# A change to a kernel

A Trainium2 kernel in Tile. Each change is traced through the code before it is run; then its result is given, and at the end why.

## The inputs

From the reference program:

~~~python
D_MODEL = 2048
BATCH = 1
SEQ = 1024
DEPTH = 1
ATTN_HEAD_DIM = 64
ATTN_WIDTH = D_MODEL // 2
ATTN_HEADS = ATTN_WIDTH // ATTN_HEAD_DIM
ATTN_KV_HEADS = ATTN_HEADS // 4
ATTN_GROUP = ATTN_HEADS // ATTN_KV_HEADS
ATTN_KV_COLS = ATTN_KV_HEADS * ATTN_HEAD_DIM
WINDOW = 128
BLOCK = 128
HALO = -(-WINDOW // BLOCK)
N_BUCKETS = 32
MAX_DISTANCE = 128
RET_WIDTH = D_MODEL - ATTN_WIDTH
RET_HEADS = 8
RET_VAL_DIM = RET_WIDTH // RET_HEADS
RET_KEY_DIM = RET_VAL_DIM // 2
RET_QK_COLS = RET_HEADS * RET_KEY_DIM
CHUNK = 128
ROPE_BASE = 10000.0
MIX_WIDTH = ATTN_WIDTH + RET_WIDTH
SPLIT_SIZES = (ATTN_WIDTH, ATTN_KV_COLS, ATTN_KV_COLS, ATTN_WIDTH,
               RET_QK_COLS, RET_QK_COLS, RET_WIDTH, RET_WIDTH)
IN_WIDTH = sum(SPLIT_SIZES)
EPS = 1e-6
kernel_name = 'hymba_swa_retention_block'
_drawn_inputs = setup_inputs
def setup_inputs(seed: int = 0) -> dict:
    key = jax.random.key(seed)
    ks = jax.random.split(key, 12)
    f32 = jnp.float32
    x = jax.random.normal(ks[0], (BATCH, SEQ, D_MODEL), f32)
    norm_w = 1.0 + 0.02 * jax.random.normal(ks[1], (DEPTH, D_MODEL), f32)
    w_in = jax.random.normal(ks[2], (DEPTH, D_MODEL, IN_WIDTH), f32) * D_MODEL ** -0.5
    attn_sink = 0.5 * jax.random.normal(ks[3], (DEPTH, ATTN_HEADS), f32)
    rel_bias = 0.1 * jax.random.normal(ks[4], (N_BUCKETS, ATTN_HEADS), f32)
    attn_out_norm_w = 1.0 + 0.02 * jax.random.normal(ks[5], (DEPTH, ATTN_WIDTH), f32)
    scales = jnp.log(2.0 ** (5.0 + jnp.arange(RET_HEADS, dtype=f32)) - 1.0)
    ret_decay_fwd = scales[None] + 0.05 * jax.random.normal(ks[6], (DEPTH, RET_HEADS), f32)
    ret_decay_bwd = scales[None] + 0.05 * jax.random.normal(ks[7], (DEPTH, RET_HEADS), f32)
    ret_gn_w = 1.0 + 0.02 * jax.random.normal(ks[8], (DEPTH, RET_WIDTH), f32)
    w_out = jax.random.normal(ks[9], (DEPTH, MIX_WIDTH, D_MODEL), f32) * MIX_WIDTH ** -0.5
    final_norm_w = 1.0 + 0.02 * jax.random.normal(ks[10], (D_MODEL,), f32)
    return {'x': x, 'norm_w': norm_w, 'w_in': w_in, 'attn_sink': attn_sink,
            'rel_bias': rel_bias, 'attn_out_norm_w': attn_out_norm_w,
            'ret_decay_fwd': ret_decay_fwd, 'ret_decay_bwd': ret_decay_bwd,
            'ret_gn_w': ret_gn_w, 'w_out': w_out, 'final_norm_w': final_norm_w}
def setup_inputs(seed=0):
    import zlib
    import numpy as np
    out = dict(_drawn_inputs(seed))
    spreads = {}
    factors = {'attn_sink': 8.0, 'attn_out_norm_w': 7.398, 'ret_gn_w': 8.0, 'final_norm_w': 2.863}
    for name, (base, spread) in spreads.items():
        noise = np.random.default_rng([zlib.crc32(name.encode()), seed]).standard_normal(out[name].shape)
        drawn = base * np.exp(spread * noise) if base else spread * noise
        out[name] = __import__('jax').numpy.asarray(drawn.astype(out[name].dtype))
    for name, factor in factors.items():
        out[name] = (out[name] * factor).astype(out[name].dtype)
    return out
~~~

## The kernel

This version passes the check below. Parts that the changes do not touch are left out, as marked.

~~~python
from collections import deque
from contextlib import ExitStack
import concourse.bass as bass
import concourse.tile as tile
from concourse import mybir
from concourse._compat import with_exitstack
from concourse.masks import make_identity
F32 = mybir.dt.float32
F32R = mybir.dt.float32r
AF = mybir.ActivationFunctionType
ALU = mybir.AluOpType
PSUM = bass.MemoryType.PSUM
DRAM = bass.MemoryType.DRAM
S, D, E = 1024, 2048, 5632
NK = D // 128
NT = S // 128
EPS = 1e-6
ATT, RET = 0, 1024
STD = [("ka", 0), ("va", 0), ("qa", 0), ("qa", 1), ("qa", 2), ("qa", 3)]
FAST = []
for _p in range(4):
    FAST += [("qk", _p), ("vr", _p)]
    FAST += [("ga", 2 * _p), ("ga", 2 * _p + 1)] if _p < 2 else []
FAST += [("gr", _p) for _p in range(4)]
NS, NF = len(STD), len(FAST)
W_STD = 8 * NS
@with_exitstack
def hybrid_block(ctx: ExitStack, tc: tile.TileContext, a: dict, out: bass.AP):
    nc = tc.nc
    V, A, G, T, SP = nc.vector, nc.scalar, nc.gpsimd, nc.tensor, nc.sync
    dram = ctx.enter_context(tc.tile_pool(name="dram", bufs=1, space=DRAM))
    gd = dram.tile([2048, S], F32, name="gd")
    md = dram.tile([2048, S], F32, name="md")
    mpd = dram.tile([8, 128, 2, S], F32, name="mpd")
    kd = dram.tile([256, S], F32, name="kd")
    vd = dram.tile([4, 128, 8, 64], F32, name="vd")
    br = dram.tile([16, 512], F32, name="br")
    bd = dram.tile([16, 128, 512], F32, name="bd")
    dd = dram.tile([8, 128, 128], F32, name="dd")
    qdd = dram.tile([4, 128, 2, 128], F32, name="qdd")
    rbd = dram.tile([128, S], F32, name="rbd")
    qsd = dram.tile([8, 2, 128, S], F32, name="qsd")
    cd = dram.tile([2, 28, 128, S], F32, name="cd")
    yd = dram.tile([NF, 4, 128, 512], F32, name="yd")
    rqk = dram.tile([4, 2, 128, S], F32, name="rqk")
    vrd = dram.tile([4, 128, 8, 256], F32, name="vrd")
    cp = ctx.enter_context(tc.tile_pool(name="const", bufs=1))
    hp = ctx.enter_context(tc.tile_pool(name="h", bufs=1))
    wp = ctx.enter_context(tc.tile_pool(name="w", bufs=1))
    com = ctx.enter_context(tc.tile_pool(name="com", bufs=1))
    ps = ctx.enter_context(tc.tile_pool(name="ps", bufs=1, space=PSUM))
    ph_ctx = ctx.enter_context(ExitStack())
    stp = ph_ctx.enter_context(tc.tile_pool(name="start", bufs=1))
    hT = hp.tile([128, 28, 1024], F32R, name="hT")
    ident = cp.tile([128, 128], F32, name="ident")
    nw = cp.tile([128, NK], F32, name="nw")
    ew = cp.tile([128, 16], F32, name="ew")
    nsink = cp.tile([128, 16], F32, name="nsink")
    sink = cp.tile([128, 16], F32, name="sink")
    kdec = cp.tile([128, 16], F32, name="kdec")
    cdec = cp.tile([128, 16], F32, name="cdec")
    rcol = cp.tile([128, 8], F32, name="rcol")
    mhalf = cp.tile([128, 8], F32, name="mhalf")
    ones = cp.tile([128, 2], F32, name="ones")
    cnt = [0]
    phase = [stp]
    def nm(p):
        cnt[0] += 1
        return f"{p}{cnt[0]}"
    pend, given, serial = deque(), {}, {}
    def out_of(pool, shape, dt, tag, bufs):
        n = given[tag] = given.get(tag, -1) + 1
        last = max((k for k, x in enumerate(pend) if x[2][0] == tag and x[2][1] <= n - bufs), default=-1)
        for _ in range(last + 1):
            pend.popleft()[1]()
        t = pool.tile(shape, dt, tag=tag, name=nm(tag + "_"), bufs=bufs)
        serial[t.name] = (tag, n)
        return t
    def store(dst, src, t, then=None, delay=5):
        def go():
            SP.dma_start(dst, src)
            if then is not None:
                then()
        pend.append((pt[0] + delay, go, serial[t.name]))
    def flush(everything=False):
        while pend and (everything or pend[0][0] <= pt[0]):
            pend.popleft()[1]()
    def t2(dt=F32):
        return out_of(com, [128, 512], dt, "t2", 6)
    def et_(tag):
        return out_of(com, [128, 512], F32, tag, 2 if tag == "e12" else 1)
    def rt(dt):
        return wp.tile([128, 512], dt, tag="r", name=nm("r"), bufs=8)
    def wpair(i):
        return tuple(wp.tile([128, 512], F32R, tag=t, name=nm(t), bufs=3) for t in ("wh", "wl"))
    def small(k, tag, bufs=1):
        return phase[0].tile([128, k], F32, tag=tag, name=nm(tag), bufs=bufs)
    def psum(tag, bufs):
        return ps.tile([128, 512], F32, tag=tag, name=nm("ps" + tag), bufs=bufs)
    def pS():
        return psum("S", 2)
    def pT():
        return psum("T", 1)
    def pO():
        return psum("O", 1)
    def pM():
        return [psum("Ma", 2), psum("Ma", 2), psum("Mb", 2), psum("Mb", 2)]
    def tt(eng, o, x, y, op):
        eng.tensor_tensor(o, x, y, op)
    def stt(eng, o, x, s, y, op0, op1):
        eng.scalar_tensor_tensor(o, x, s, y, op0, op1)
    def split(o_hi, o_lo, x, eng=None):
        A.copy(o_hi, x)
        tt(eng or V, o_lo, x, o_hi.bitcast(F32), ALU.subtract)
    def rsqrt_small(v, k, tag, bufs=1):
        y = small(k, tag + "y", bufs)
        t = small(k, tag + "t", bufs)
        tt(G, y, v, mhalf[:, :k], ALU.pow)
        tt(V, t, v, y, ALU.mult)
        tt(V, t, t, y, ALU.mult)
        V.tensor_scalar(t, t, -0.5, 1.5, ALU.mult, ALU.add)
        return y, t
    def col_to_rows(col, dst):
        for h in range(2):
            p = pS()
            for i in range(4):
                c = 4 * h + i
                T.matmul(
                    p[:, 128 * i : 128 * i + 128],
                    col[:, c : c + 1].to_broadcast([128, 128]),
                    ident,
                    start=(i == 0),
                    stop=True,
                    skip_group_check=True,
                )
            A.copy(dst[h], p)
    wraw, wsp = {}, {}
    n_w = [W_STD]
    def w_src(i):
        if i >= W_STD:
            return a["w_out"][(i - W_STD) % 64]
        u, j = divmod(i, 8)
        return a["w_in"][8 * u + (j + 7) % 8 if u == NS - 1 else i]
    def w_load(i):
        if i < n_w[0] and i not in wraw and i not in wsp:
            r = et_(("e11", "e21")[i % 2] if i < W_STD else ("e11", "e22", "e21", "e12")[i % 4])
            SP.dma_start(r, w_src(i))
            wraw[i] = r
    def w_split(i):
        if i < n_w[0] and i not in wsp:
            hi, lo = wpair(i)
            split(hi, lo, wraw.pop(i), G if i < W_STD else V)
            wsp[i] = (hi, lo)
# ... lines 154 to 173 left out
    def point():
        pt[0] += 1
        flush()
        if pt[0] >= due[0]:
            due[0] = max(due[0], pt[0] - 1) + pace[0]
            pump(jobs, 1)
        pump(post, 1)
        if pt[0] >= adue[0]:
            adue[0] = max(adue[0], pt[0] - 1) + apace[0]
            pump(aux, 1)
    def drain(queue, until):
        while until not in done:
            if not queue:
                flush(True)
                if until is None or until in done:
                    return
            g, _ = queue[0]
            try:
                queue[0] = (g, next(g))
            except StopIteration:
                queue.popleft()
    xraw, xrest = {}, {}
    def t4():
        return stp.tile([128, 1024], F32, tag="t4", name=nm("t4_"), bufs=5)
    def x_load(k):
        if k < NK:
            xraw[k] = t4()
            if k:
                SP.dma_start(xraw[k], a["xT"][k])
            else:
                for z in range(2):
                    SP.dma_start(xraw[k][:, 512 * z : 512 * z + 512], a["xT"][k][:, 512 * z : 512 * z + 512])
    def hx(k, part, c0, c1):
        if k < 14:
            return hT[:, 2 * k + part, c0:c1]
        z = c0 // 512
        return xrest[k, part, z][:, c0 - 512 * z : c1 - 512 * z]
# ... lines 211 to 227 left out
    def setup():
        make_identity(nc, ident)
        SP.dma_start(ew, a["ew"])
        sb = a["attn_sink"]
        SP.dma_start(sink, bass.AP(tensor=sb.tensor, offset=sb.offset, ap=[[0, 128], [1, 16]]))
        G.memset(mhalf, -0.5)
        V.tensor_scalar(ew, ew, 0.5, None, ALU.mult)
        V.tensor_scalar(nsink, sink, -1.0, None, ALU.mult)
        yield
# ... lines 237 to 249 left out
    def bias_copies(g):
        yield ready("rows")
        for h in range(4 * g, 4 * g + 4):
            r = t2()
            b0 = br[h : h + 1, 0:512]
            SP.dma_start(r, bass.AP(tensor=b0.tensor, offset=b0.offset, ap=[[0, 128], [1, 512]]))
            yield
            yield
            store(bd[h], r, r, (lambda: done.add(("bias", g))) if h % 4 == 3 else None, 1)
            yield
# ... lines 260 to 280 left out
        for _ in range(7):
# ... lines 282 to 345 left out
    def combine(ph):
        loaded = {}
        def load(j):
            loaded[j] = [t4() for _ in range(2)]
            for y in range(2):
                SP.dma_start(loaded[j][y], a["xT"][8 * ph + 4 * y + j])
# ... lines 352 to 355 left out
        for j in range(4):
            b = []
            for y in range(2):
                k = 8 * ph + 4 * y + j
                for z in range(2):
                    b.append(loaded[j][y][:, 512 * z : 512 * z + 512])
                    stt(V, b[-1], b[-1], nw[:, k : k + 1], rb[z], ALU.mult, ALU.mult)
            b11, b12, b21, b22 = b
            def row(p, t):
                c = out_of(stp, [128, 1024], F32R, "crow", 4)
                split(c[:, 0:512], c[:, 512:1024], t)
                last = (lambda: done.add(("built", ph))) if (j, p) == (3, 5) else None
                store(cd[ph, 4 * p + j], c.bitcast(F32), c, last)
            row(0, b11)
            yield
            tt(V, b11, b12, b11, ALU.subtract)
            row(3, b11)
            yield
            tt(V, b12, b22, b12, ALU.subtract)
            row(4, b12)
            yield
            tt(V, b11, b22, b11, ALU.subtract)
            row(2, b11)
            yield
            row(6, b22)
            yield
            row(1, b21)
            yield
            tt(V, b21, b21, b11, ALU.subtract)
            row(5, b21)
            if j + 2 < 4:
                load(j + 2)
            yield
    def k_post(tiles):
        while "rb" not in done:
            yield
        for b, t in enumerate(tiles):
            et, hf = b // 2, b % 2
            stt(V, t, t, 0.125, rb[hf], ALU.mult, ALU.mult)
            store(kd[128 * et : 128 * et + 128, 512 * hf : 512 * hf + 512], t, t)
            yield
    def q_post(i, tiles):
# ... lines 398 to 410 left out
    def attn_job(g):
        att = phase[0]
        def k4(dt):
            return att.tile([128, 1024], dt, tag="k4", name=nm("k4_"), bufs=3)
        kh, kl, vs = k4(F32R), k4(F32R), k4(F32R)
        bias, qj, P, PT, st = {}, {}, {}, {}, {}
        def load_bias(h):
            bias[h] = att.tile([128, 384], F32, tag="bias", name=nm("bias"), bufs=3)
            b0 = bd[4 * g + h : 4 * g + h + 1, 0:1, 127:128]
            SP.dma_start(bias[h], bass.AP(tensor=b0.tensor, offset=b0.offset, ap=[[511, 128], [1, 384]]))
        def q_load(b2):
            pr, n = divmod(2 * b2, 8)
            q = att.tile([128, 2, 256], F32R, tag="qj", name=nm("qj"), bufs=2)
            for part in range(2):
                src = qsd[2 * g + pr, part, :, 128 * n : 128 * n + 256]
                SP.dma_start(q[64 * part : 64 * part + 64].bitcast(F32), src.rearrange("(c d) t -> d c t", c=2))
            qj[b2] = q
# ... lines 428 to 431 left out
        for hf in range(2):
# ... lines 433 to 435 left out
            raws.append(kr)
        vr = t2()
        SP.dma_start(vr, vd[g].rearrange("p t d -> p (t d)"))
        yield
        for hf in range(2):
            split(kh[:, 512 * hf : 512 * hf + 512], kl[:, 512 * hf : 512 * hf + 512], raws[hf])
        vr3 = vr.rearrange("p (t d) -> p t d", d=64)
        vs3 = vs.rearrange("p (t d) -> p t d", d=128)
        A.copy(vs3[:, :, 0:64], vr3)
        tt(V, vs3[:, :, 64:128], vr3, vs3[:, :, 0:64].bitcast(F32), ALU.subtract)
        yield
        for t in range(32 + 8):
            if t < 32:
                b, c = divmod(t, 2)
                pr, n = divmod(b, 8)
                head = 4 * g + 2 * pr + c
                m0, m1 = max(n - 1, 0), min(n + 2, 8)
                W, k0 = 128 * (m1 - m0), 128 * (m0 - n + 1)
                q = qj[b // 2][:, c, 128 * (n % 2) : 128 * (n % 2) + 128]
# ... lines 455 to 460 left out
                x = att.tile([128, 388], F32, tag="P", name=nm("P"), bufs=5)
                V.tensor_copy(x[:, W : W + 1], nsink[:, head : head + 1])
                P[t] = x
                V.tensor_tensor_reduce(
                    x[:, :W], p[:, :W], bias[2 * pr + c][:, k0 : k0 + W], -1.0, nsink[:, head : head + 1],
                    ALU.add, ALU.min, nmx[:, c : c + 1],
                )
                A.activation(
                    x[:, : W + 1], x[:, : W + 1], AF.Exp, bias=nmx[:, c : c + 1], scale=-1.0, accum_out=sums[:, c : c + 1]
                )
                if c == 1:
                    V.reciprocal(sums, sums)
                    y = P[t - 1]
                    V.tensor_scalar(y[:, :W], y[:, :W], sums[:, 0:1], None, ALU.mult)
                    A.activation(x[:, :W], x[:, :W], AF.Copy, scale=sums[:, 1:2])
                if t in (4, 16):
                    load_bias(2 if t == 4 else 3)
                if t % 4 == 0 and t + 4 < 32:
                    q_load(t // 4 + 1)
            if t >= 6 and t % 2 == 0 and (t - 6) // 2 < 16:
                b = (t - 6) // 2
                pr, n = divmod(b, 8)
                m0, m1 = max(n - 1, 0), min(n + 2, 8)
                hi, lo = PT.pop(b)
                o = pO()
                for i in range(m1 - m0):
                    T.matmul(o[:, :256], vs3[:, m0 + i, :], hi[:, i, :, :], start=(i == 0), stop=False)
                    T.matmul(o[:, :256], vs3[:, m0 + i, :], lo[:, i, :, :], start=False, stop=(i == m1 - m0 - 1))
                u = out_of(att, [128, 2, 128], F32, "u", 3)
                A.copy(u.rearrange("p h q -> p (h q)"), o[:, :256])
                last = (lambda: done.add(("attn", g))) if b == 15 else None
                store(mpd[2 * g + pr, :, :, 128 * n : 128 * n + 128], u, u, last)
            if t >= 4 and t - 4 < 32:
# ... lines 494 to 501 left out
                if c == 0:
                    PT[b] = tuple(
                        att.tile([128, 3, 2, 128], F32R, tag=w, name=nm(w), bufs=1) for w in ("PTh", "PTl")
# ... lines 505 to 510 left out
    def attn_sum(g):
        for kk in (2 * g, 2 * g + 1):
            for hf in range(2):
                sl = slice(512 * hf, 512 * hf + 512)
                x, y = t2(), t2()
                for part, z in ((0, x), (1, y)):
                    SP.dma_start(z, mpd[kk, 64 * part : 64 * part + 64, :, sl].rearrange("d h t -> (d h) t"))
                yield
                yield
                tt(V, x, x, y, ALU.add)
                last = (lambda: done.add(("sum", g))) if kk % 2 and hf else None
                store(md[128 * kk : 128 * kk + 128, sl], x, x, last)
                if kk:
                    A.activation(y, x, AF.Square)
                    tt(G, acc[0][:, sl], acc[0][:, sl], y, ALU.add)
                else:
                    A.activation(acc[0][:, sl], x, AF.Square)
                yield
    def attn_norm():
# ... lines 530 to 539 left out
        for _ in range(5):
            yield
        rA = phase[0].tile([128, 1024], F32, tag="k4", name="rA", bufs=3)
# ... lines 543 to 546 left out
    def ret_job(p):
        rp = phase[0]
        def r4(tag):
            return rp.tile([128, 1024], F32, tag=tag, name=nm(tag), bufs=1)
        rq, rk = r4("rq"), r4("rk")
        vt = rp.tile([128, 8, 256], F32, tag="vt", name=nm("vt"))
# ... lines 553 to 555 left out
        dt = rp.tile([128, 2, 128], F32, tag="dt", name=nm("dt"))
        SP.dma_start(dt, dd[2 * p : 2 * p + 2].rearrange("h j i -> j h i"))
        qd = rp.tile([128, 2, 128], F32, tag="qd", name=nm("qd"))
# ... lines 559 to 561 left out
        kT, SD, ST, QS, O = {}, {}, {}, {}, {}
        kcol = kdec.rearrange("p (d h) -> p h d", d=2)[:, 2 * p : 2 * p + 2, :]
        def k_tr(h):
            q = pT()
            for c in range(4):
                T.transpose(q[:, 128 * c : 128 * c + 128], rk[:, 512 * h + 128 * c : 512 * h + 128 * c + 128], ident)
            kT[h] = r4(f"kT{h}")
            dst = kT[h].rearrange("p (c a d x) -> p c a d x", c=4, a=2, d=2)
            src = q.rearrange("p (c a x) -> p c a x", c=4, a=2)
            for ah in range(2):
                for d in range(2):
                    A.activation(dst[:, :, ah, d, :], src[:, :, ah, :], AF.Copy, scale=kcol[:, ah, d : d + 1])
        def s_t(ah, h):
            q = pS()
            for c in range(4):
                sl = slice(512 * h + 128 * c, 512 * h + 128 * c + 128)
                T.matmul(
                    q[:, 128 * c : 128 * c + 128], rk[64 * ah : 64 * ah + 64, sl], rq[64 * ah : 64 * ah + 64, sl],
                    start=(c == 0), stop=True, skip_group_check=True,
                )
            sd = rp.tile([128, 4, 128], F32, tag="sd", name=nm("sd"), bufs=2)
            tt(V, sd, q.rearrange("p (c i) -> p c i", c=4), dt[:, ah : ah + 1, :].to_broadcast([128, 4, 128]), ALU.mult)
            SD[ah, h] = sd
        def vsl(c8, ah):
            return vt[:, c8, 128 * ah : 128 * ah + 128]
        def kv(ah, h):
            q = pS()
            k4 = kT[h].rearrange("p (c a x) -> p c a x", c=4, a=2)
            for c in range(4):
                T.matmul(
                    q[:, 128 * c : 128 * c + 128], k4[:, c, ah, :], vsl(4 * h + c, ah),
                    start=(c == 0), stop=True, skip_group_check=True,
                )
            if h == 0:
                ST[ah] = r4("ST")
                G.memset(ST[ah][0:64, 0:128], 0.0)
                G.memset(ST[ah][64:128, 896:1024], 0.0)
            s = ST[ah]
            if h == 0:
                V.tensor_copy(s[64:128, 0:384], q[64:128, 128:512])
            else:
                V.tensor_copy(s[64:128, 384:896], q[64:128, :])
            gf = cdec[0:64, 2 * p + ah : 2 * p + ah + 1]
            for c in range(4):
                n = 4 * h + c
                if n < 7:
                    stt(V, s[0:64, 128 * n + 128 : 128 * n + 256], s[0:64, 128 * n : 128 * n + 128], gf,
                        q[0:64, 128 * c : 128 * c + 128], ALU.mult, ALU.add)
            if h == 1:
                gb = cdec[64:128, 8 + 2 * p + ah : 9 + 2 * p + ah]
                for n in range(5, -1, -1):
                    stt(V, s[64:128, 128 * n : 128 * n + 128], s[64:128, 128 * n + 128 : 128 * n + 256], gb,
                        s[64:128, 128 * n : 128 * n + 128], ALU.mult, ALU.add)
        def q_dec(ah):
            x = r4("qs")
            src = rq[64 * ah : 64 * ah + 64, :].rearrange("p (c i) -> p c i", c=8)
            for d in range(2):
                tt(G if d else V, x[64 * d : 64 * d + 64, :].rearrange("p (c i) -> p c i", c=8), src,
                   qd[64 * ah : 64 * ah + 64, d : d + 1, :].to_broadcast([64, 8, 128]), ALU.mult)
            QS[ah] = x
        def o_mm(ah, h, part):
            if part == 0:
                O[ah, h] = pO()
            o = O[ah, h]
            for c in (0, 1) if part == 0 else (2, 3):
                n = 4 * h + c
                T.matmul(o[:, 128 * c : 128 * c + 128], SD[ah, h][:, c, :], vsl(n, ah),
                         start=(c == 0), stop=False, skip_group_check=True)
                T.matmul(o[:, 128 * c : 128 * c + 128], QS[ah][:, 128 * n : 128 * n + 128],
                         ST[ah][:, 128 * n : 128 * n + 128], start=False, stop=True, skip_group_check=True)
            if part == 1:
                stats = small(24, "bst", 2)
                mv = small(8, "bmv", 2)
                on = rp.tile([128, 4, 128], F32, tag="on", name=nm("on"), bufs=2)
                A.copy(on.rearrange("p c d -> p (c d)"), o)
                for c in range(4):
                    V.bn_stats(stats[:, 6 * c : 6 * c + 6], on[:, c, :])
                    V.bn_aggr(mv[:, 2 * c : 2 * c + 2], stats[:, 6 * c : 6 * c + 6])
                mv2 = mv.rearrange("p (c z) -> p c z", z=2)
                v = small(4, "bnv", 2)
                V.tensor_scalar(v, mv2[:, :, 1], EPS, None, ALU.add)
                y, t = rsqrt_small(v, 4, "bn", 2)
                tt(V, y, y, t, ALU.mult)
                stt(V, t, mv2[:, :, 0], -1.0, y, ALU.mult, ALU.mult)
                for c in range(4):
                    A.activation(on[:, c, :], on[:, c, :], AF.Identity, bias=t[:, c : c + 1], scale=y[:, c : c + 1])
                O[ah, h] = on
        def o_tr(ah, h):
            on = O.pop((ah, h))
            q = pT()
            for c in range(4):
                T.transpose(q[:, 128 * c : 128 * c + 128], on[:, c, :], ident)
            e0 = RET + 128 * (2 * p + ah)
            so = t2()
            A.copy(so, q)
            last = (lambda: done.add(("ret", p))) if (ah, h) == (1, 1) else None
            store(md[e0 : e0 + 128, 512 * h : 512 * h + 512], so, so, last)
        k_tr(0)
        s_t(0, 0)
        yield
        k_tr(1)
        q_dec(0)
        yield
        kv(0, 0)
        yield
        kv(0, 1)
        yield
        s_t(0, 1)
        yield
        o_mm(0, 0, 0)
        yield
        o_mm(0, 0, 1)
        yield
        s_t(1, 0)
        yield
        o_mm(0, 1, 0)
        yield
        o_tr(0, 0)
        o_mm(0, 1, 1)
        yield
        kv(1, 0)
        q_dec(1)
        yield
        kv(1, 1)
        yield
        o_tr(0, 1)
        s_t(1, 1)
        yield
        o_mm(1, 0, 0)
        yield
        o_mm(1, 0, 1)
        yield
        o_mm(1, 1, 0)
        yield
        yield
        o_tr(1, 0)
        o_mm(1, 1, 1)
        for _ in range(4):
            yield
        o_tr(1, 1)
        yield
    omix = {}
    def orow(r, part):
        return hT[:, r, 512 * part : 512 * part + 512] if r < 28 else omix[r][part]
    mixing = deque()
    def premix(kk):
        for hf in range(2):
            sl = slice(512 * hf, 512 * hf + 512)
            r, g, n = t2(), t2(), t2()
            SP.dma_start(r, md[128 * kk : 128 * kk + 128, sl])
            SP.dma_start(g, gd[128 * kk : 128 * kk + 128, sl])
            SP.dma_start(n, rbd[:, sl])
            yield
            yield
            tt(G, g, g, n, ALU.mult)
            yield
            stt(V, r, r, ew[:, kk : kk + 1], g, ALU.mult, ALU.mult)
            store(md[128 * kk : 128 * kk + 128, sl], r, r, (lambda: done.add(("pre", kk))) if hf else None)
    def mixed_load(kk, hf):
        r, g = t2(), None
        sl = slice(512 * hf, 512 * hf + 512)
        SP.dma_start(r, md[128 * kk : 128 * kk + 128, sl])
        if kk >= 8:
            g = t2()
            SP.dma_start(g, gd[128 * kk : 128 * kk + 128, sl])
        mixing.append((kk, hf, r, g))
    def mixed_row():
        kk, hf, r, g = mixing.popleft()
        if g is not None:
            stt(V, r, r, ew[:, kk : kk + 1], g, ALU.mult, ALU.mult)
        row = 16 * hf + kk
        if row >= 28:
            omix[row] = (rt(F32R), rt(F32R))
        split(orow(row, 0), orow(row, 1), r)
    def evac(u, b, p, st):
        kind, i = STD[u]
        hf = b % 2
        d = t2()
        if kind == "va":
# ... lines 741 to 747 left out
            for z in range(2):
                store(
                    vd[:, :, 2 * b + z, :].rearrange("g p d -> p g d"),
                    d[:, 256 * z : 256 * z + 256].rearrange("p (g d) -> p g d", g=4), d,
                )
        elif kind == "ka":
            (V.tensor_copy if b % 2 else A.copy)(d, p)
        else:
            tt(V, d, p, rb[hf], ALU.mult)
        st.append(d)
    def c_load(ph, r):
        SP.dma_start(hT[:, r, :].bitcast(F32), cd[ph, r])
    SP.dma_start(nw, a["nw"])
    w_load(0)
    x_load(0)
# ... lines 763 to 779 left out
    def ready(*names):
        return lambda: all(n in done for n in names)
    def attention(g):
        yield ready(("qa", g), ("bias", g), "att")
        yield from attn_job(g)
    def after(gen, *names):
        yield ready(*names)
        yield from gen
# ... lines 788 to 790 left out
    for u, (kind, i) in enumerate(STD):
# ... lines 792 to 794 left out
        st = []
        last_u = u == NS - 1
        for pos in range(NK):
# ... lines 798 to 806 left out
            if last_u and pos == 0:
# ... lines 808 to 810 left out
                phase[0] = ph_ctx.enter_context(tc.tile_pool(name="att", bufs=1, reuse_waits="tile"))
                acc[0] = phase[0].tile([128, 1024], F32, tag="acc", name="acc")
                done.add("att")
                for g in range(1, 4):
                    aux.append((bias_copies(g), None))
                for g in range(4):
                    aux.append((after(attn_sum(g), ("attn", g)), None))
                apace[0] = 4.0
            if last_u and pos >= 3:
                for r in range(2 * pos - 6, 2 * pos - 4):
                    c_load(0, r)
            wh, wl = wsp[wi]
            first, last = pos == 0, pos == NK - 1
            for b in range(4):
                p = banks[b]
                if kind == "va":
                    for z in range(2):
                        s0 = 128 * (2 * b + z)
# ... lines 829 to 852 left out
    raws, sums, ready_w, banks, outs = {}, {}, {}, {}, {}
    def raw_load(q, names):
        if q < 2 * NF:
            for x in names:
                raws[q, x] = rt(F32)
                SP.dma_start(raws[q, x], a["w_fast"][q, int(str(x)[-1])])
# ... lines 859 to 864 left out
    def prep(q, p):
        def w(x):
            return raws[q, x]
        if p == 0:
            src = raws.pop((q, "early 0"), None) or w(0)
        elif p == 1:
            src = raws.pop((q, "early 1"), None) or w(1)
        elif p == 2:
            s1, s2 = rt(F32), rt(F32)
            sums[q] = (s1, s2)
            tt(G, s1, w(2), w(3), ALU.add)
            tt(G, s2, s1, w(0), ALU.subtract)
            src = s2
        elif p == 3:
            src = sums[q][0]
        elif p == 4:
            tt(G, w(2), w(0), w(2), ALU.subtract)
            src = w(2)
        elif p == 5:
            src = w(3)
        else:
            src = sums[q][1]
        hi, lo = wpair(q)
        split(hi, lo, src, G)
        ready_w[q, p] = (hi, lo)
        if p == 3:
            tt(G, sums[q][1], w(1), sums[q][1], ALU.subtract)
        for at, names in loads.get((q, p), ()):
            raw_load(at, names)
    def multiply(q, p):
        if p in (0, 1, 3):
            banks[q, "abc"[(0, 1, 3).index(p)]] = psum("Ma" if p == 0 else "Mb", 2)
        bank = banks[q, {0: "a", 2: "a", 4: "a", 5: "a", 1: "b", 3: "c", 6: "c"}[p]]
        wh, wl = ready_w.pop((q, p))
        for j in range(4):
            ws = slice(128 * j, 128 * j + 128)
            hh, hl = hT[:, 4 * p + j, 0:512], hT[:, 4 * p + j, 512:1024]
            T.matmul(bank, wh[:, ws], hh, start=(j == 0 and p in (0, 1, 3)), stop=False, skip_group_check=True)
            T.matmul(bank, wh[:, ws], hl, start=False, stop=False, skip_group_check=True)
            T.matmul(bank, wl[:, ws], hh, start=False, stop=(j == 3), skip_group_check=True)
            point()
    later = deque()
    def partial(q, b):
        if (q, b) not in outs:
            outs[q, b] = et_(("e11", "e12", "e21", "e22")[b])
            if q >= NF:
                SP.dma_start(outs[q, b], yd[q - NF, b])
        return outs[q, b]
    def collect(q, p):
        x, ph = q % NF, q // NF
        ba, bb, bc = (banks.get((q, c)) for c in "abc")
        def take(b, bank):
            o = partial(q, b)
            if ph:
                tt(V, o, bank, o, ALU.add)
            else:
                A.copy(o, bank)
            return o
        if p == 0:
            take(0, ba)
        elif p == 1:
            tt(V, outs[q, 0], bb, outs[q, 0], ALU.add)
            deliver(q, 0)
        elif p == 2:
            take(1, ba)
        elif p == 4:
            take(3, ba)
            tt(V, outs[q, 3], bc, outs[q, 3], ALU.add)
            deliver(q, 3)
        elif p == 5:
            take(2, ba)
            deliver(q, 2)
        elif p == 6:
            tt(V, outs[q, 1], bc, outs[q, 1], ALU.add)
            deliver(q, 1)
    count = {}
    def deliver(q, b):
        t = outs.pop((q, b))
        if q < NF:
            store(yd[q, b], t, t)
            return
        kind, i = FAST[q - NF]
        et, hf = b // 2, b % 2
        sl = slice(512 * hf, 512 * hf + 512)
        def finished():
            count[kind, i] = count.get((kind, i), 0) + 1
            if count[kind, i] == 4:
                done.add((kind, i))
        if kind in ("ga", "gr"):
            e = t2()
            A.activation(e, t, AF.Tanh, scale=0.5)
            stt(V, t, e, 1.0, t, ALU.add, ALU.mult)
            c = (0 if kind == "ga" else 8) + 2 * i + et
            store(gd[128 * c : 128 * c + 128, sl], t, t, finished)
        elif kind == "qk":
            cs, sn = t2(), t2()
            SP.dma_start(cs, a["cos"][:, sl])
            SP.dma_start(sn, a["sin"][:, sl])
            def rope():
                sh = t2()
                V.stream_shuffle(sh, t, [i ^ 1 for i in range(32)])
                tt(G, t, t, cs, ALU.mult)
                tt(V, sh, sh, sn, ALU.mult)
                tt(V, t, t, sh, ALU.add)
                store(rqk[i, et, :, sl], t, t, finished)
            later.append(rope)
        else:
            def to_tokens():
                p = pT()
                for c in range(4):
                    T.transpose(p[:, 128 * c : 128 * c + 128], t[:, 128 * c : 128 * c + 128], ident)
                o = t2()
                A.copy(o, p)
                dst = vrd[i, :, 4 * hf : 4 * hf + 4, 128 * et : 128 * et + 128]
                store(dst, o.rearrange("p (c e) -> p c e", c=4), o, finished)
            later.append(to_tokens)
    slots = []
    for q in range(2 * NF):
# ... lines 983 to 993 left out
        else:
            slots += [(q, 2), (q, 3), (q, 4)]
    slots += [(2 * NF - 1, 5), (2 * NF - 1, 6)]
    LAST = 2 * NF - 1
    def retention(p):
        yield ready(("qk", p), ("vr", p), "ret")
        yield from ret_job(p)
    raw_load(0, (0, 1, 2, 3))
    prep(*slots[0])
    for r in range(26, 28):
        c_load(0, r)
    prep(*slots[1])
    step[0] = 16 * NS
    old = deque()
    for n, (q, p) in enumerate(slots):
        if n + 2 < len(slots):
            prep(*slots[n + 2])
        if n + 1 < len(slots):
            q1, p1 = slots[n + 1]
            if q1 >= NF and p1 in (0, 2, 4, 5):
                partial(q1, {0: 0, 2: 1, 4: 3, 5: 2}[p1])
        multiply(q, p)
        now, ready_fns = later, list(later)
        later.clear()
        collect(q, p)
        for f in ready_fns:
            f()
        if old:
            pp = old.popleft()
            for j in range(4):
                c_load(1, 4 * pp + j)
        if q == NF - 1:
            old.append(p)
        if (q, p) == (NF + 2, 2):
            drain(jobs, ("attn", 3))
            drain(aux, ("sum", 3))
# ... lines 1030 to 1032 left out
            phase[0] = ph_ctx.enter_context(tc.tile_pool(name="ret", bufs=1, reuse_waits="tile"))
# ... lines 1034 to 1051 left out
            w_load(W_STD)
            w_load(W_STD + 1)
            w_split(W_STD)
    while mixing:
        mixed_row()
    base = 16 * NS
    outp = None
    half1 = deque(range(16))
    for hf in range(2):
        ys = []
        for cb in range(4):
# ... lines 1063 to 1066 left out
            for k in range(NK):
# ... lines 1068 to 1080 left out
                if un == 0 and k == 14:
                    ph_ctx.close()
                    outp = phase[0] = ph_ctx.enter_context(tc.tile_pool(name="outp", bufs=1, reuse_waits="tile"))
                    fw = outp.tile([128, D], F32, name="fw")
# ... lines 1085 to 1127 left out
def evac_out(nc, a, outp, ys, hf, cb, b, p, nm, t2):
    if cb == 0:
        y = outp.tile([128, D], F32, tag="y", name=nm("y"), bufs=4)
        q = outp.tile([128, 4], F32, tag="yq", name=nm("yq"), bufs=8)
        ys.append((y, q))
    y, q = ys[b]
    r = t2()
    tok = 512 * hf + 128 * b
    sl = slice(512 * cb, 512 * cb + 512)
    nc.sync.dma_start(r, a["x"][tok : tok + 128, sl])
    nc.vector.tensor_tensor(y[:, sl], p, r, ALU.add)
    nc.scalar.activation(r, y[:, sl], AF.Square, accum_out=q[:, cb : cb + 1])
def finish_out(nc, ys, which, fw, out, hf, rsqrt_small, small):
    V = nc.vector
# ... lines 1142 to 1154 left out
def finish_last(nc, a, outp, yq, p, fw, out, rsqrt_small, small, nm, t2):
    V, A = nc.vector, nc.scalar
# ... lines 1157 to 1164 left out
        sl = slice(512 * cb, 512 * cb + 512)
# ... lines 1166 to 1168 left out
        sl, c = slice(1536 + 256 * z, 1792 + 256 * z), slice(256 * z, 256 * z + 256)
        V.tensor_tensor(y[:, sl], p[:, c], r[:, c], ALU.add)
        nc.scalar.activation(r[:, c], y[:, sl], AF.Square, accum_out=h[:, z : z + 1])
    sl = slice(1536, 2048)
# ... lines 1173 to 1178 left out
        sl = slice(512 * cb, 512 * cb + 512)
# ... lines 1180 to 1214 left out
def _layout(i):
# ... lines 1216 to 1219 left out
    qa, ka, va, ga, qr, kr, vr, gr = 0, 1024, 1280, 1536, 2560, 3072, 3584, 4608
    def columns(kind, n):
        if kind == "qk":
            return np.concatenate([w[:, qr + 128 * n : qr + 128 * n + 128], w[:, kr + 128 * n : kr + 128 * n + 128]], axis=1)
        c0 = {"qa": qa, "ka": ka, "va": va, "ga": ga, "vr": vr, "gr": gr}[kind] + 256 * n
        c = w[:, c0 : c0 + 256]
        return c[:, paired(256)] if kind == "ga" else c
    def paired(n):
        return np.arange(n).reshape(-1, 2, 64).transpose(0, 2, 1).reshape(-1)
# ... lines 1229 to 1253 left out
def kernel(**inputs):
# ... lines 1255 to 1258 left out
    arrays, args = {}, {}
    for name, v in _layout(inputs).items():
        v = np.ascontiguousarray(v)
        arrays["in_" + name] = v
        args[name] = nc.dram_tensor("in_" + name, v.shape, mybir.dt.from_np(v.dtype), kind="ExternalInput").ap()
    out = nc.dram_tensor("out_0", (S, D), F32, kind="ExternalOutput").ap()
# ... lines 1265 to 1269 left out
~~~

## The check

Each version is built for the chip and then run in the instruction-level simulator with its race detector on. The run must end, and the outputs must be finite and agree with the reference within bounds. A version can fail by a data race, a semaphore race, a deadlock, NaN or inf, wrong values, a read of memory that it has not written, or a refusal by the build. The simulator fills memory that was never written with NaN and refuses most reads of bytes that still belong to an earlier tile. Tile gives a tile its slot at its first write; tiles of one tag take their slots in the order in which the code first writes them, while other ready work may be reordered; a deadlock over slots is found when the kernel is built.

## Change 1, to the kernel above

~~~diff
--- before.py
+++ after.py
@@ -40,7 +40,7 @@
     qdd = dram.tile([4, 128, 2, 128], F32, name="qdd")
     rbd = dram.tile([128, S], F32, name="rbd")
     qsd = dram.tile([8, 2, 128, S], F32, name="qsd")
-    cd = dram.tile([2, 28, 128, S], F32, name="cd")
+    cd = dram.tile([2, 28, 128, 512], F32, name="cd")
     yd = dram.tile([NF, 4, 128, 512], F32, name="yd")
     rqk = dram.tile([4, 2, 128, S], F32, name="rqk")
     vrd = dram.tile([4, 128, 8, 256], F32, name="vrd")
@@ -98,9 +98,9 @@
     def psum(tag, bufs):
         return ps.tile([128, 512], F32, tag=tag, name=nm("ps" + tag), bufs=bufs)
     def pS():
-        return psum("S", 2)
+        return psum("ST", 3)
     def pT():
-        return psum("T", 1)
+        return psum("ST", 3)
     def pO():
         return psum("O", 1)
     def pM():
@@ -116,10 +116,12 @@
         y = small(k, tag + "y", bufs)
         t = small(k, tag + "t", bufs)
         tt(G, y, v, mhalf[:, :k], ALU.pow)
+        newton(t, v, y)
+        return y, t
+    def newton(t, v, y):
         tt(V, t, v, y, ALU.mult)
         tt(V, t, t, y, ALU.mult)
         V.tensor_scalar(t, t, -0.5, 1.5, ALU.mult, ALU.add)
-        return y, t
     def col_to_rows(col, dst):
         for h in range(2):
             p = pS()
@@ -194,7 +196,7 @@
                 queue.popleft()
     xraw, xrest = {}, {}
     def t4():
-        return stp.tile([128, 1024], F32, tag="t4", name=nm("t4_"), bufs=5)
+        return out_of(stp, [128, 1024], F32, "t4", 5)
     def x_load(k):
         if k < NK:
             xraw[k] = t4()
@@ -360,29 +362,23 @@
                 for z in range(2):
                     b.append(loaded[j][y][:, 512 * z : 512 * z + 512])
                     stt(V, b[-1], b[-1], nw[:, k : k + 1], rb[z], ALU.mult, ALU.mult)
+                yield
             b11, b12, b21, b22 = b
-            def row(p, t):
-                c = out_of(stp, [128, 1024], F32R, "crow", 4)
-                split(c[:, 0:512], c[:, 512:1024], t)
+            for p, x, y in ((0, b11, 0), (6, b22, 1), (1, b21, 1)):
+                store(cd[ph, 4 * p + j], x, loaded[j][y])
+            def less(p, x, y):
+                c = out_of(stp, [128, 512], F32, "crow", 8)
+                tt(V, c, x, y, ALU.subtract)
                 last = (lambda: done.add(("built", ph))) if (j, p) == (3, 5) else None
-                store(cd[ph, 4 * p + j], c.bitcast(F32), c, last)
-            row(0, b11)
-            yield
-            tt(V, b11, b12, b11, ALU.subtract)
-            row(3, b11)
-            yield
-            tt(V, b12, b22, b12, ALU.subtract)
-            row(4, b12)
-            yield
-            tt(V, b11, b22, b11, ALU.subtract)
-            row(2, b11)
-            yield
-            row(6, b22)
-            yield
-            row(1, b21)
-            yield
-            tt(V, b21, b21, b11, ALU.subtract)
-            row(5, b21)
+                store(cd[ph, 4 * p + j], c, c, last)
+                return c
+            c1 = less(3, b12, b11)
+            yield
+            c2 = less(2, b22, c1)
+            yield
+            less(4, b22, b12)
+            yield
+            less(5, b21, c2)
             if j + 2 < 4:
                 load(j + 2)
             yield
@@ -444,6 +440,15 @@
         A.copy(vs3[:, :, 0:64], vr3)
         tt(V, vs3[:, :, 64:128], vr3, vs3[:, :, 0:64].bitcast(F32), ALU.subtract)
         yield
+        def normalise(b):
+            n = b % 8
+            W = 128 * (min(n + 2, 8) - max(n - 1, 0))
+            sums = st.pop(b)[1]
+            V.reciprocal(sums, sums)
+            x, y = P[2 * b], P[2 * b + 1]
+            V.tensor_scalar(x[:, :W], x[:, :W], sums[:, 0:1], None, ALU.mult)
+            A.activation(y[:, :W], y[:, :W], AF.Copy, scale=sums[:, 1:2])
+        yield
         for t in range(32 + 8):
             if t < 32:
                 b, c = divmod(t, 2)
@@ -468,15 +473,14 @@
                 A.activation(
                     x[:, : W + 1], x[:, : W + 1], AF.Exp, bias=nmx[:, c : c + 1], scale=-1.0, accum_out=sums[:, c : c + 1]
                 )
-                if c == 1:
-                    V.reciprocal(sums, sums)
-                    y = P[t - 1]
-                    V.tensor_scalar(y[:, :W], y[:, :W], sums[:, 0:1], None, ALU.mult)
-                    A.activation(x[:, :W], x[:, :W], AF.Copy, scale=sums[:, 1:2])
+                if c == 0 and b:
+                    normalise(b - 1)
                 if t in (4, 16):
                     load_bias(2 if t == 4 else 3)
                 if t % 4 == 0 and t + 4 < 32:
                     q_load(t // 4 + 1)
+            if t == 32:
+                normalise(15)
             if t >= 6 and t % 2 == 0 and (t - 6) // 2 < 16:
                 b = (t - 6) // 2
                 pr, n = divmod(b, 8)
@@ -640,12 +644,18 @@
                 mv2 = mv.rearrange("p (c z) -> p c z", z=2)
                 v = small(4, "bnv", 2)
                 V.tensor_scalar(v, mv2[:, :, 1], EPS, None, ALU.add)
-                y, t = rsqrt_small(v, 4, "bn", 2)
-                tt(V, y, y, t, ALU.mult)
-                stt(V, t, mv2[:, :, 0], -1.0, y, ALU.mult, ALU.mult)
-                for c in range(4):
-                    A.activation(on[:, c, :], on[:, c, :], AF.Identity, bias=t[:, c : c + 1], scale=y[:, c : c + 1])
-                O[ah, h] = on
+                y = small(4, "bny", 2)
+                tt(G, y, v, mhalf[:, :4], ALU.pow)
+                O[ah, h] = (on, mv2, v, y)
+        def o_fin(ah, h):
+            on, mv2, v, y = O[ah, h]
+            t = small(4, "bnt", 2)
+            newton(t, v, y)
+            tt(V, y, y, t, ALU.mult)
+            stt(V, t, mv2[:, :, 0], -1.0, y, ALU.mult, ALU.mult)
+            for c in range(4):
+                A.activation(on[:, c, :], on[:, c, :], AF.Identity, bias=t[:, c : c + 1], scale=y[:, c : c + 1])
+            O[ah, h] = on
         def o_tr(ah, h):
             on = O.pop((ah, h))
             q = pT()
@@ -656,50 +666,37 @@
             A.copy(so, q)
             last = (lambda: done.add(("ret", p))) if (ah, h) == (1, 1) else None
             store(md[e0 : e0 + 128, 512 * h : 512 * h + 512], so, so, last)
-        k_tr(0)
-        s_t(0, 0)
-        yield
-        k_tr(1)
-        q_dec(0)
-        yield
-        kv(0, 0)
-        yield
-        kv(0, 1)
-        yield
-        s_t(0, 1)
-        yield
-        o_mm(0, 0, 0)
-        yield
-        o_mm(0, 0, 1)
-        yield
-        s_t(1, 0)
-        yield
-        o_mm(0, 1, 0)
-        yield
-        o_tr(0, 0)
-        o_mm(0, 1, 1)
-        yield
-        kv(1, 0)
-        q_dec(1)
-        yield
-        kv(1, 1)
-        yield
-        o_tr(0, 1)
-        s_t(1, 1)
-        yield
-        o_mm(1, 0, 0)
-        yield
-        o_mm(1, 0, 1)
-        yield
-        o_mm(1, 1, 0)
-        yield
-        yield
-        o_tr(1, 0)
-        o_mm(1, 1, 1)
-        for _ in range(4):
-            yield
-        o_tr(1, 1)
-        yield
+        for todo in (
+            ((k_tr, 0), (q_dec, 0)),
+            ((s_t, 0, 0),),
+            ((k_tr, 1),),
+            ((kv, 0, 0),),
+            ((s_t, 0, 1),),
+            ((kv, 0, 1),),
+            (),
+            (),
+            ((o_mm, 0, 0, 0),),
+            ((o_mm, 0, 0, 1),),
+            ((s_t, 1, 0),),
+            ((o_fin, 0, 0), (o_mm, 0, 1, 0)),
+            ((o_mm, 0, 1, 1),),
+            ((o_tr, 0, 0), (kv, 1, 0), (q_dec, 1)),
+            ((kv, 1, 1),),
+            ((o_fin, 0, 1),),
+            ((s_t, 1, 1),),
+            ((o_tr, 0, 1),),
+            ((o_mm, 1, 0, 0),),
+            ((o_mm, 1, 0, 1),),
+            ((o_mm, 1, 1, 0),),
+            ((o_fin, 1, 0), (o_mm, 1, 1, 1)),
+            (),
+            ((o_tr, 1, 0), (o_fin, 1, 1)),
+            (),
+            ((o_tr, 1, 1),),
+        ):
+            for f, *args in todo:
+                f(*args)
+            yield
     omix = {}
     def orow(r, part):
         return hT[:, r, 512 * part : 512 * part + 512] if r < 28 else omix[r][part]
@@ -714,6 +711,7 @@
             yield
             yield
             tt(G, g, g, n, ALU.mult)
+            yield
             yield
             stt(V, r, r, ew[:, kk : kk + 1], g, ALU.mult, ALU.mult)
             store(md[128 * kk : 128 * kk + 128, sl], r, r, (lambda: done.add(("pre", kk))) if hf else None)
@@ -755,8 +753,12 @@
         else:
             tt(V, d, p, rb[hf], ALU.mult)
         st.append(d)
+    staged = {}
     def c_load(ph, r):
-        SP.dma_start(hT[:, r, :].bitcast(F32), cd[ph, r])
+        staged[r] = t2()
+        SP.dma_start(staged[r], cd[ph, r])
+    def c_split(r):
+        split(hT[:, r, 0:512], hT[:, r, 512:1024], staged.pop(r))
     SP.dma_start(nw, a["nw"])
     w_load(0)
     x_load(0)
@@ -816,8 +818,11 @@
                 for g in range(4):
                     aux.append((after(attn_sum(g), ("attn", g)), None))
                 apace[0] = 4.0
-            if last_u and pos >= 3:
+            if last_u and pos >= 2:
                 for r in range(2 * pos - 6, 2 * pos - 4):
+                    if r >= 0:
+                        c_split(r)
+                for r in range(2 * pos - 4, 2 * pos - 2):
                     c_load(0, r)
             wh, wl = wsp[wi]
             first, last = pos == 0, pos == NK - 1
@@ -953,20 +958,24 @@
         if kind in ("ga", "gr"):
             e = t2()
             A.activation(e, t, AF.Tanh, scale=0.5)
-            stt(V, t, e, 1.0, t, ALU.add, ALU.mult)
-            c = (0 if kind == "ga" else 8) + 2 * i + et
-            store(gd[128 * c : 128 * c + 128, sl], t, t, finished)
+            def gate():
+                stt(V, t, e, 1.0, t, ALU.add, ALU.mult)
+                c = (0 if kind == "ga" else 8) + 2 * i + et
+                store(gd[128 * c : 128 * c + 128, sl], t, t, finished)
+            later.append(gate)
         elif kind == "qk":
             cs, sn = t2(), t2()
             SP.dma_start(cs, a["cos"][:, sl])
             SP.dma_start(sn, a["sin"][:, sl])
             def rope():
                 sh = t2()
-                V.stream_shuffle(sh, t, [i ^ 1 for i in range(32)])
+                V.stream_shuffle(sh, t, [z ^ 1 for z in range(32)])
                 tt(G, t, t, cs, ALU.mult)
                 tt(V, sh, sh, sn, ALU.mult)
-                tt(V, t, t, sh, ALU.add)
-                store(rqk[i, et, :, sl], t, t, finished)
+                def add():
+                    tt(V, t, t, sh, ALU.add)
+                    store(rqk[i, et, :, sl], t, t, finished)
+                later.append(add)
             later.append(rope)
         else:
             def to_tokens():
@@ -1001,10 +1010,10 @@
     raw_load(0, (0, 1, 2, 3))
     prep(*slots[0])
     for r in range(26, 28):
-        c_load(0, r)
+        c_split(r)
     prep(*slots[1])
     step[0] = 16 * NS
-    old = deque()
+    old, coming = deque(), deque()
     for n, (q, p) in enumerate(slots):
         if n + 2 < len(slots):
             prep(*slots[n + 2])
@@ -1018,12 +1027,15 @@
         collect(q, p)
         for f in ready_fns:
             f()
-        if old:
-            pp = old.popleft()
-            for j in range(4):
-                c_load(1, 4 * pp + j)
+        for _ in range(2):
+            if old and old[0][0] <= n:
+                c_split(old.popleft()[1])
+            if coming:
+                r = coming.popleft()
+                c_load(1, r)
+                old.append((n + 1, r))
         if q == NF - 1:
-            old.append(p)
+            coming.extend(4 * p + j for j in range(4))
         if (q, p) == (NF + 2, 2):
             drain(jobs, ("attn", 3))
             drain(aux, ("sum", 3))
~~~

### Trace

1. Hunks in order.
   - `cd` rows shrink from S to 512 floats.
   - `pS`/`pT` share PSUM tag "ST", bufs 3.
   - `newton` is factored out of `rsqrt_small`.
   - `t4` goes through `out_of`.
   - `combine` stores b11, b22, b21 straight from t4 tiles and puts the differences in "crow" [128,512] F32, bufs 8.
   - `attn_job` gets `normalise(b)`, one block late, and one more yield.
   - `o_mm` is cut into `o_mm` and `o_fin`, with a new order table.
   - `premix` gets one more yield.
   - `c_load` stages in t2 and `c_split` writes hT.
   - The last STD unit loads at pos>=2 and splits one pos later.
   - `gate` and `add` are deferred through `later`.
   - Queues `coming`/`old` feed the phase-1 rows.

2. PSUM: the old tags were S 2, T 1, O 1, Ma 2, Mb 2 = 8 banks; now ST 3, O 1, Ma 2, Mb 2 = 8. Every printed `pS`/`pT` user evacuates within the same step, so among them no ST bank is held while another is awaited. The swap is sound.

3. `combine` algebra. Old rows: 3 = b12-b11, 4 = b22-b12, 2 = b22-(b12-b11), 5 = b21-row2, and 0, 6, 1 plain. New: c1 = b12-b11, c2 = b22-c1, `less(4, b22, b12)`, `less(5, b21, c2)`. All seven match. Sources are no longer overwritten, so delayed stores read the right values. Their third argument `loaded[j][y]` needs `serial`, which `t4` now fills through `out_of`. Crow stays at 16 KiB (4 x 4096 to 8 x 2048). `pend` is FIFO, so "built" from (3, 5) follows all the other rows.

4. Last STD unit: loads at pos 2 are rows 0,1; at pos 3, split 0,1 and load 2,3; at pos 15, split 24,25 and load 26,27; after the loop `c_split` handles 26,27. `w_src` rotates the pairs by `(j + 7) % 8`, so pos 2 uses k=0 (rows 0,1) and pos 15 uses k=13 (rows 26,27). Each split follows the last use of its rows. `A.copy` rounds to F32R and V takes the remainder from a full-F32 source. The operands are legal.

5. Attention: at t=2b, `normalise(b - 1)` touches P[2b-2] and P[2b-1]; the consumer at t takes t-4, so P[2b-2] is needed at t=2b+2. At t=2: P[0], P[1], consumed at 4 and 5. At t=30: P[28], P[29], consumed at 32 and 33. At t=32: P[30], P[31], consumed at 34 and 35. P bufs 5 holds t-4..t. W is recomputed with the same formula. Allocation of `nmx`/`sums` and any other use of `st` is left out; whether their bufs allow one block of delay cannot be seen.

6. Retention table. SD bufs 2: third tile at `s_t(1,0)`, after `o_mm(0,0,1)`; fourth at `s_t(1,1)`, after `o_mm(0,1,1)`. "on" bufs 2: third in `o_mm(1,0,1)`, after `o_tr(0,0)`; fourth in `o_mm(1,1,1)`, after `o_tr(0,1)`. "bny": third after `o_fin(0,0)`, fourth after `o_fin(1,0)` in the same step. O has one bank and each `o_mm(.., 1)` copies it before the next part 0. `ST`, bufs 1, is rewritten at `kv(1,0)` after `o_mm(0,1,1)`. Each `o_fin` precedes its `o_tr`, so `O.pop` yields a tile.

7. Phase-1 rows: `coming` gets four per (NF-1, p) slot and two are loaded per slot, each split one slot later. The slot order is partly left out. With the interleave the printed tail suggests, (NF-1,6) lies about seven slots before (NF,6), and rows 24..27 need five. The splits come in time on that order, and each follows its old reader.

8. t2 pressure: can `sh` meet its own `cs`? `cs` is index m, `sn` m+1, two staged rows after `collect` are m+2 and m+3, and `sh` in the next slot is m+4+J, with J the tiles jobs take in between. At J=2 (`x, y = t2(), t2()` in `attn_sum`), `sh` is m+6 and needs one of the six slots, that of `cs` or of a later tile. But `tt(G, t, t, cs, ...)` overwrites t only after the shuffle has read it into `sh`, which is a cycle if no other of the six slots can come free. It needs a coincidence in roughly two slots; `pump` and the pacing are left out, so this stays possible, not shown.

9. Deferred `gate`: who runs it? `ready_fns = list(later)` is taken before `collect(q, p)`, so a closure appended in slot n runs in slot n+1. Middle trip: e11 delivered at p=1, gate one slot later, next e11 a whole unit later; fine. `add` runs two slots later, also before reuse.

10. Last trip: `slots += [(2 * NF - 1, 5), (2 * NF - 1, 6)]`. In slot (LAST, 5), `deliver(q, 2)` appends a gate, run in slot (LAST, 6). There `collect` at p=6 calls `deliver(q, 1)` with kind "gr", i=3 and appends a gate after `ready_fns` was copied. No slot follows. The printed text after the loop is `while mixing: mixed_row()`, then `base = ...`; none of it runs `later`. In the old code `deliver` stored "gr" at once, and the last four FAST entries are "gr", so nothing needed a final pass. No hunk adds one.

11. Which bytes are missing: b=1 gives et=0, hf=1, c = 8+6+0 = 14, so `gd[1792:1920, 512:1024]` is never stored. `mixed_load(14, 1)` reads exactly `gd[128 * kk : ..., sl]` for kk=14, hf=1, and `mixed_row` multiplies it. `count["gr", 3]` also stops at 3. `flush` cannot help, because the store was never put in `pend`. Only an unprinted line (1034 to 1051, or inside the output loop) that runs `later` could rescue it.

12. Ranking: on the printed lines the missing last gate occurs on every schedule. A DMA would then read DRAM never written, filled with NaN. The t2 cycle would be met earlier, at build, but is only possible. The forecast is a read of never-written memory, with real doubt left by the unseen lines.

Verdict before the run: it reads memory that it has not written, or goes out of bounds (chance of passing: 40 in 100).

### Result

The version produced NaN or inf.

~~~text
NonfiniteError: gd_57 has 65536 nan elements, 100%
~~~

## Trying a fix

Steps 10 and 11 found this fault. The `gate` appended in slot (`LAST`, 6) never runs, so a 128 by 512 block of `gd` stays unwritten: exactly the 65536 NaN elements, 100%, of `gd_57`. The last unit needs its gates run at once.

~~~diff
--- before.py
+++ after.py
@@ -963,5 +963,8 @@
                 c = (0 if kind == "ga" else 8) + 2 * i + et
                 store(gd[128 * c : 128 * c + 128, sl], t, t, finished)
-            later.append(gate)
+            if q == 2 * NF - 1:
+                gate()
+            else:
+                later.append(gate)
         elif kind == "qk":
             cs, sn = t2(), t2()
~~~

All four blocks of the last unit are stored by `deliver` itself, as in the passing kernel, each before any later reuse of its own tag by `w_load`. Earlier units keep the deferral, and their last gate still has a slot to run in. No tile is added, so space is unchanged. The build already passed, so the slot cycle of step 8 is unlikely. A wrong value or race hidden behind the NaN remains the risk. Chance of passing: 80 in 100.

The patched version passed the check.

The run confirms that the gates of the last unit, run at once, cure the fault; the patched version was not run on a chip. "needs its gates run at once" is too strong: only the gate of slot (`LAST`, 6) lacked a later slot, and it had to run before `gd` is read. The deferral is given up for all four blocks. The forecast's order against `w_load` rests on a left-out condition.

## Why change 1 failed

A closure put in `later` runs only if a later slot takes it, because `ready_fns = list(later)` is copied before `collect(q, p)`. The rule comes from that order in the code; the simulator's NaN fill makes it visible. Before the change `deliver` queued the "gr" store itself, and the last four FAST entries are "gr", so `later` held nothing at the end. A chip would be harmed too (not run): it would multiply by whatever the DRAM held.

The trace in hindsight. The trace reached the real cause; the message reports NaN elements where the trace forecast a read of memory never written. Steps 10 and 11 decided it, and they hold. The result settles the doubt of steps 11 and 12: no left-out line runs `later` before `gd` is read. It also settles step 8: the failing version was built and ran, so the `cs` cycle was not met, and the patched version keeps the same `cs` lines and passes. Step 9 weighs only the reuse of `t`, not that of `sh` among the six t2 slots; the patched version keeps `add` deferred and passes, so that reuse did no harm there. Step 5 rested partly on the left-out `nmx`/`sums` allocation, step 7 on a guessed slot order, and step 8 on the left-out pacing.

To carry over. When work is moved into a queue that the next loop trip runs, trace the last trip: find what it appends after the queue was copied, and look for a line after the loop that runs it. Compare the bytes left unstored with the later reads.
